# A change to a kernel

A Trainium2 kernel in raw Bass. Each change is traced through the code before it is run; then its result is given, and at the end why.

## The inputs

From the reference program:

~~~python
D_MODEL = 2048
BATCH = 1
SEQ = 256
DEPTH = 1
N_Q_HEADS = 16
N_KV_HEADS = 4
Q_GROUP = N_Q_HEADS // N_KV_HEADS
HEAD_DIM = 128
WINDOW = 128
BLOCK = 128
ATTN_WIDTH = N_Q_HEADS * HEAD_DIM
KV_WIDTH = N_KV_HEADS * HEAD_DIM
SSM_WIDTH = D_MODEL // 2
SSM_GROUP = 16
SSM_GROUPS = SSM_WIDTH // SSM_GROUP
SSM_STATE = 64
DT_MIN = 1e-3
DT_MAX = 1e-1
PEER_HEADS = 8
N_KEYS = 128
N_EXPERTS = N_KEYS * N_KEYS
PEER_QDIM = 256
PEER_HALF = PEER_QDIM // 2
PEER_TOPK = 16
PEER_TOKEN_BLOCK = 128
RMS_EPS = 1e-6
IN_WIDTH = ATTN_WIDTH + 2 * KV_WIDTH + SSM_WIDTH + 2 * D_MODEL
IN_SPLITS = (ATTN_WIDTH, ATTN_WIDTH + KV_WIDTH, ATTN_WIDTH + 2 * KV_WIDTH,
             ATTN_WIDTH + 2 * KV_WIDTH + SSM_WIDTH,
             ATTN_WIDTH + 2 * KV_WIDTH + SSM_WIDTH + D_MODEL)
MIX_WIDTH = D_MODEL
ATTN_WIDTH_2 = MIX_WIDTH // 2
REC_WIDTH = MIX_WIDTH - ATTN_WIDTH_2
N_ATTN_HEADS = 8
V_HEAD_DIM = ATTN_WIDTH_2 // N_ATTN_HEADS
QK_NOPE_DIM = 128
QK_ROPE_DIM = 64
Q_BLOCK = 128
def setup_inputs(seed=0):
    out = dict(first_inputs(seed))
    for name, value in second_inputs(seed + 1).items():
        if name != "x":
            out[name + "_2"] = value
    return out
def setup_inputs(seed=0):
    import zlib
    import numpy as np
    out = dict(_drawn_inputs(seed))
    spreads = {}
    factors = {'mix_norm_g': 3.569,
     'q_norm_g': 6.414,
     'k_norm_g': 6.442,
     'attn_sink': 3.943,
     'ssm_a_re': 64.0,
     'q_norm_g_2': 2.703,
     'k_head_norm_g_2': 2.68,
     'b_rgate_2': 6.192,
     'b_igate_2': 2.901,
     'ffn_norm_g_2': 7.547,
     'ssm_b_re': 2.902,
     'ssm_b_im': 2.893,
     'ssm_c_re': 2.805,
     'ssm_c_im': 2.923,
     'ffn_norm_g': 4.398,
     'conv_b_2': 3.257,
     'attn_out_norm_g_2': 2.903,
     'rec_out_norm_g_2': 2.909}
    for name, (base, spread) in spreads.items():
        noise = np.random.default_rng([zlib.crc32(name.encode()), seed]).standard_normal(out[name].shape)
        drawn = base * np.exp(spread * noise) if base else spread * noise
        out[name] = __import__('jax').numpy.asarray(drawn.astype(out[name].dtype))
    for name, factor in factors.items():
        out[name] = (out[name] * factor).astype(out[name].dtype)
    return out
~~~

## The kernel

This version passes the check below. Parts that the changes do not touch are left out, as marked.

~~~python
from contextlib import ExitStack
import numpy as np
import concourse.bass as bass
from concourse import mybir
F32 = mybir.dt.float32
I32 = mybir.dt.int32
U32 = mybir.dt.uint32
ALU = mybir.AluOpType
ACT = mybir.ActivationFunctionType
AX = mybir.AxisListType.X
ds = bass.ds
P = 128
# ... lines 13 to 19 left out
EPS = 1e-6
ROUND = 12582912.0
TWO_PI_BELOW = float(np.nextafter(np.float32(2 * np.pi), np.float32(0)))
HUGE = 1e30
NQ, NKV, HD, WINDOW = 16, 4, 128, 128
GQ = NQ // NKV
SSM_W = 1024
SSM_K = SSM_W // P
PAIRS = 4
NKEY, TOPK, PH = 128, 16, 8
UNITS = NT * PH
TOK_G = P // TOPK
GRP = P // TOK_G
RING = 8
GATHERS = 2 * UNITS * TOPK
DENSE = 32
SKIP = 32768
Q_LORA, KV_LORA, ROPE, NH2 = 512, 256, 64, 8
NOPE = 128
QKD = NOPE + ROPE
W_C = Q_LORA + KV_LORA + ROPE
REC = 1024
CONV = 4
LRU_C = 8.0
ROPE_THETA = 10000.0
PI_A, PI_B = 6.28125, 0.0019340515136718750
PI_C = float(2 * np.pi - PI_A - PI_B)
R_U, R_QKV, R_GATE, R_GLU, R_AO, R_WO, R_PQ = 0, 1, 4, 8, 10, 12, 14
R_IN2, R_MID, R_WO2, R_PQ2 = 16, 19, 20, 22
B_U, B_QKV, B_GLU, B_AO, B_WO, B_PQ = 0, 1, 8, 12, 14, 16
B_IN2, B_UQ, B_WO2, B_PQ2 = 20, 23, 27, 31
BC = 128
CHUNKS = 2 * PH
QUERY_SLOTS = (0, 1, 2, 3)
MORE_USES = (2, 2, 2, 2, -2, -2, -2, -2)
def uses(b, r):
    return r + MORE_USES[b] if isinstance(r, int) and r >= R_IN2 else r
def query_slot(i, r_pq):
    b = QUERY_SLOTS[i % 4]
# ... lines 59 to 64 stand in the diff
    def add(self, ins):
        ins.then_inc(self.sem, 1)
        self.n += 1
        return self.n
    def wait(self, upto=None):
        upto = self.n if upto is None else upto
        if upto:
            self.eng.wait_ge(self.sem, upto)
    def link(self, ins):
        self.add(ins)
        self.wait()
    def clear(self):
        self.wait()
# ... lines 78 to 91 stand in the diff
FIRST_UP = 169
NORM_2 = 269
def gate_batch_at(n):
    return GATE_AT.get(n)
def up_part_at(n):
    return min(max(n - FIRST_UP, 0) * 4 // 3, 4 * DENSE)
def two_blocks(nc, a, out):
    ctx = ExitStack()
    with ctx:
        def sb(name, cols, dt=F32):
            return ctx.enter_context(nc.sbuf_tensor(name, [P, cols], dt))
        def sem(name):
            return ctx.enter_context(nc.semaphore(name))
        wring = sb("wring", SLOTS * SLOT)
        big = sb("big", SLOTS * SLOT)
        xs = sb("xs", NT * D)
        hs = sb("hs", NT * D)
        ht = sb("ht", KD * T)
        sc = sb("sc", 7168)
        cn = sb("cn", 976)
        wslot = wring[:, :].rearrange("p (s c) -> p s c", s=SLOTS)
        gslot = big[:, :].rearrange("p (s c) -> p s c", s=SLOTS)
        x = xs[:, :].rearrange("p (t c) -> p t c", t=NT)
        h = hs[:, :].rearrange("p (t c) -> p t c", t=NT)
        hT = ht[:, :].rearrange("p (k n) -> p k n", k=KD)
        uT = hs[:, 0:2048].rearrange("p (k n) -> p k n", k=SSM_K)
        yT = hs[:, 2048:4096].rearrange("p (k n) -> p k n", k=SSM_K)
        proj = big[:, 0:14336].rearrange("p (t c) -> p t c", t=NT)
        C_K, C_V, C_GA, C_GB = 2048, 2560, 3072, 5120
        ident = cn[:, 0:128]
        iota_t = cn[:, 128:384]
        mask_b = cn[:, 384:386]
        mask_c = cn[:, 416:544]
        quarter = cn[:, 544:546]
        nslope = cn[:, 546:562]
        sink = cn[:, 562:578]
        nsink = cn[:, 578:594]
        ssm_d = cn[:, 594:602]
        stat = cn[:, 602:634]
# ... lines 131 to 212 left out
        turned = sem("indices_turned")
        stage_t_ready = sem("indices_by_row_ready")
        row_full = [sem(f"row_full{b}") for b in range(RING)]
        dots_done = sem("expert_dots")
        up_used = sem("up_rows_used")
        gelu_ready = sem("gelu_ready")
        wrep_ready = sem("weights_spread")
        v_done = sem("weights_turned")
# ... lines 221 to 273 left out
        def cut(base, sizes):
            at, res = base, []
# ... lines 276 to 324 left out
        d_idx, u_idx, gate_m = usub(rDI2), usub(rUI), sub(rGM)
# ... lines 326 to 329 left out
        w_blocks = sub(rBL).rearrange("p (b g c) -> p b g c", b=2, g=GRP)
# ... lines 331 to 477 left out
        def _(pool):
            st = Steps(pool, pls)
            st.add(pool.memset(ident, 0.0))
            st.add(pool.memset(cn[:, 384:546], 0.0))
            st.add(pool.memset(big[:, 16128:16384], 0.0))
            st.add(pool.memset(ones_c, 1.0))
            st.wait()
            st.add(pool.affine_select(out=ident, in_=ident, compare_op=ALU.not_equal, fill=1.0, base=0,
                                      pattern=[[-1, P]], channel_multiplier=1))
            st.link(pool.iota(iota_t, pattern=[[1, T]], base=0, channel_multiplier=0,
                             allow_small_or_imprecise_dtypes=True))
            for half in range(2):
                rows = slice(64 * half, 64 * half + 64)
                st.link(pool.memset(mask_b[rows, half:half + 1], 1.0))
                of_half = mask_c[rows, :].rearrange("p (q f c) -> p q f c", q=PAIRS, f=2)[:, :, half, :]
                st.link(pool.memset(of_half, 1.0))
            st.add(pool.memset(quarter[:, 1:2], 0.25))
            for i in range(NQ):
                st.add(pool.memset(nslope[:, i:i + 1], -float(2.0 ** (-8.0 * (i + 1) / NQ))))
            st.wait()
            pool.sem_inc(consts_ready, 1)
            with pool.Fori(0, SSM_K) as k:
                pool.wait_ge(bc_loaded, k * BC + BC)
                pool.wait_ge(bt_done, k + 1)
                for d in range(2):
                    for part in range(2):
                        pool.tensor_tensor(
                            b_pad[:, d, part], b_st[:, part, d].unsqueeze(2).broadcast_to([P, PAIRS, 2, 16]),
                            mask_b.unsqueeze(1).unsqueeze(3).broadcast_to([P, PAIRS, 2, 16]),
                            ALU.mult).then_inc(bpad_ready, 1)
            pool.wait_ge(y_evac, SSM_K + 1)
            st.link(pool.iota(dist, pattern=[[P, NT], [-1, T]], base=0, channel_multiplier=1,
                              allow_small_or_imprecise_dtypes=True))
            pool.sem_inc(dist_ready, 1)
            pool.wait_ge(dist_ready, 2)
            for sign in (1, -1):
                st.link(pool.affine_select(out=dist, in_=dist, compare_op=ALU.is_ge, fill=HUGE, base=WINDOW,
                                           pattern=[[-sign * P, NT], [sign, T]], channel_multiplier=-sign))
            pool.sem_inc(dist_ready, 1)
            def slot_free(layer, m):
                if m == 6:
                    pool.wait_ge(keys_evac, 4 * (layer + 1))
# ... lines 520 to 533 stand in the diff
                    out=gslot[:, m % RING, :], out_offset=None, in_=table[0],
                    in_offset=bass.IndirectOffsetOnAxis(ap=index, axis=0),
                    bounds_check=NKEY * NKEY - 1, oob_is_err=False).then_inc(row_full[m % RING], 16)
            def popularity_constants(layer):
                pool.wait_ge(h_ready, 2 * (layer + 1))
                st.add(pool.memset(ones_m, 1.0))
                st.add(pool.memset(below, 1.0))
                st.link(pool.iota(chan, pattern=[[0, 1]], base=0, channel_multiplier=1,
                                  allow_small_or_imprecise_dtypes=True))
                st.link(pool.affine_select(out=below, in_=below, compare_op=ALU.is_gt, fill=0.0, base=0,
                                           pattern=[[-1, P]], channel_multiplier=1))
# ... lines 545 to 557 stand in the diff
                            i = u * TOPK + k
                            fetch(layer, down_place(u, k), down, d_idx[:, i:i + 1])
            popularity_constants(0)
            gathers(0, a["peer_down"], a["peer_up"])
            pool.wait_ge(x_ready, 16)
            for i in range(ROPE // 2):
                st.add(pool.memset(inv_freq[:, i:i + 1], float(
                    np.float32(ROPE_THETA) ** np.float32(-i / np.float32(ROPE // 2)))))
            st.wait()
            pool.sem_inc(consts_ready, 1)
            pool.wait_ge(c_msq, 2)
            st.link(pool.memset(causal, 0.0))
            for lo in (0, 2 * P):
                st.link(pool.affine_select(out=causal[:, lo:lo + P], in_=causal[:, lo:lo + P], compare_op=ALU.is_ge,
                                           fill=-HUGE, base=0, pattern=[[-1, P]], channel_multiplier=1))
            pool.sem_inc(consts_ready, 1)
            popularity_constants(1)
            gathers(1, a["peer_u_2"], a["peer_v_2"])
        @block.tensor
        def _(pe):
            def dense_slot(b, r, lhs, used, kt=KD, w_cols=512):
                g, per = b // 4, kt // KS
                if b % per == 0 and used is not None:
                    pe.wait_ge(pair_evac[g if per == 4 else (b // 2) % 2], used)
                pair = g if per == 4 else (b // 2) % 2
                pe.wait_ge(wfull[b], uses(b, r) * 16 + 16)
                for kk in range(KS):
                    k = (b % per) * KS + kk
                    for t in range(NT):
                        mm = pe.matmul(dense_bank[2 * pair + t][:, 0:w_cols], lhs[:, k, t * P:(t + 1) * P],
                                       wslot[:, b, kk * w_cols:(kk + 1) * w_cols], start=(k == 0),
                                       stop=(k == kt - 1))
                mm.then_inc(wused[b], 1)
            def dense_slot_T(b, r, rhs, used):
                g = b // 4
                if b % 4 == 0 and used is not None:
                    pe.wait_ge(pair_evac[g], used)
                pe.wait_ge(wfull[b], uses(b, r) * 16 + 16)
                for kk in range(KS):
# ... lines 597 to 626 left out
            def slots_by_tile(bs, r, lhs, used, kt, bank):
                pe.wait_ge(pair_evac[bank // 2], used)
                for t in range(NT):
                    for b in bs:
# ... lines 631 to 638 left out
                        elif t:
# ... lines 640 to 820 left out
            def turn_early(n):
                pe.wait_ge(spread_ready, n + 1)
                pe.matmul(tb[0][:, 256:256 + GRP], sub(rCA)[:, 0:P], tok_div, start=True, stop=True).then_inc(turned, 1)
            def query_chunk(layer, r_pq, b_pq, i):
# ... lines 825 to 827 left out
                for part in range(4):
# ... lines 829 to 837 left out
                    elif i == 0:
# ... lines 839 to 841 left out
                    elif i == 1 and part < 2:
                        turn_keys(layer, part + 2)
                    elif part == (2 if i == 1 else 0):
                        key_scores(layer, b_pq, i - 1)
                    elif (i, part) == (6, 1):
# ... lines 847 to 849 left out
                    elif (i, part) == (9, 2):
                        sum_squares(layer, 1)
                    elif (i, part) == (10, 1):
                        turn_sums(layer)
                    elif (i, part) == (10, 3):
                        list_product(layer)
                    elif i in (12, 14) and part == 2:
                        turn_early(layer * UNITS + i // 2 - 6)
# ... lines 858 to 876 left out
            def up_part(layer, i):
                c, r = divmod(i, DENSE)
                m = i // 4
                if i == 0:
                    pe.wait_ge(dd_evac, (layer + 1) * (DENSE // 2))
                    pe.wait_ge(gate_evac, (layer + 1) * GRP)
# ... lines 883 to 891 left out
            def turn_indices(n):
                pe.wait_ge(spread_ready, n + 1)
                pe.matmul(turn_bank[:, 0:GRP], sub(rCA)[:, 0:P], tok_div, start=True, stop=True).then_inc(turned, 1)
            def turn_weights(n):
                pe.wait_ge(wrep_ready, n + 1)
                pe.matmul(turn_bank[:, GRP:2 * GRP], sub(rWR), tok_div, start=True, stop=True).then_inc(v_done, 1)
            def turn_selections(layer, t):
                pe.wait_ge(stage_t_ready, layer * UNITS + (t + 1) * PH)
                if t:
                    pe.wait_ge(gate_evac, layer * GRP + GRP // 2)
                for j in range(3):
                    tr = pe.transpose(gate_bank[:, j * P:(j + 1) * P], tok_sel[:, t, j, :], ident)
                tr.then_inc(sel_done, 1)
            def dense_gates(layer, hb):
                n, bank = layer * NT * GATE_N + hb, dense_out[hb // 2 % 2]
                pe.wait_ge(hot_ready, 2 * n + 2)
                if hb == 0:
                    pe.wait_ge(dd_evac, (layer + 1) * (DENSE // 2))
                if hb % GATE_N == 0:
                    pe.wait_ge(sel_ready, 2 * (layer * NT + hb // GATE_N + 1))
                if hb % 2 == 0 and n >= 4:
                    pe.wait_ge(gate_copied, n // 2 - 1)
                for j in range(GATE_T):
                    q, col = j % 4, (hb % 2 * 2 + j // 4) * P
                    mm = pe.matmul(bank[32 * q:32 * q + 32, col:col + P], hot_a[:, j, :], hot_b[:, j, :], start=True,
                                   stop=True, skip_group_check=True)
                mm.then_inc(hot_mm, 1)
            def turn_gates(layer, b):
                n = layer * GRP + b
                pe.wait_ge(gate_copied, n + 1)
                if n:
                    pe.wait_ge(gate_evac, n)
                for j in range(4):
                    tr = pe.transpose(gate_bank[:, j * P:(j + 1) * P], gate_sb[:, j * P:(j + 1) * P], ident)
                tr.then_inc(gate_done, 1)
            def row_sums(layer, u, g):
                m, j = up_place(u, g), g // 4
                if g == 0:
                    pe.wait_ge(stat_ready, layer * UNITS + u + 1)
                if u == PH and g % 4 == 0:
                    pe.wait_ge(acc_used, 32 * layer + 4 * (j + 1))
                pe.wait_ge(row_full[m % RING], 16 * (layer * (GATHERS // RING) + m // RING + 1))
                for q in range(4):
                    mm = pe.matmul(acc_bank[j][32 * q:32 * q + 32, :], w_blocks[:, u % 2, g, :],
                                   gslot[:, m % RING, q * 512:(q + 1) * 512], start=(u % PH == 0 and g % 4 == 0),
                                   stop=(u % PH == PH - 1 and g % 4 == 3), skip_group_check=True)
                mm.then_inc(up_used, 1)
            def expert_products(layer):
                base = layer * UNITS
# ... lines 941 to 946 stand in the diff
                        if u and g == 0:
                            turn_weights(base + u - 1)
                        if gate_batch_at(n - 1) is not None and gate_batch_at(n - 1) % 2:
                            turn_gates(layer, gate_batch_at(n - 1) // 2)
                        if gate_batch_at(n) is not None:
                            dense_gates(layer, gate_batch_at(n))
                        if turned_at(n) is not None:
# ... lines 954 to 965 stand in the diff
                            scaled_tile(2, 0, 2 * (n - NORM_2))
                            scaled_tile(2, 0, 2 * (n - NORM_2) + 1)
            peer_scores(0, R_PQ, B_PQ)
            expert_products(0)
            def lru_gates():
                pe.wait_ge(gates_loaded, 32)
                pe.wait_ge(xc_ready, 1)
                for hh in range(NH2):
                    if hh >= 2:
                        pe.wait_ge(gate_act, 2 * (hh - 1))
                    for g in range(2):
                        mm = pe.matmul(mb[hh % 2][:, g * T:(g + 1) * T], w_gates[:, g, hh, :], xcT[:, hh, :],
                                       start=(g == 0), stop=True, skip_group_check=True)
                    mm.then_inc(gate_mm, 1)
            def in2_tile(t, g):
                cols = 512 if g == 0 else W_C - 512
                for b in range(4 * g, 4 * g + 4):
                    pe.wait_ge(wfull[b], uses(b, R_IN2) * 16 + 16)
                    for kk in range(KS):
                        k = (b - 4 * g) * KS + kk
                        mm = pe.matmul(dense_bank[2 * g + t][:, 0:cols], hT[:, k, t * P:(t + 1) * P],
                                       wslot[:, b, kk * cols:(kk + 1) * cols], start=(k == 0), stop=(k == KD - 1))
                    if t:
                        mm.then_inc(wused[b], 1)
            pe.wait_ge(tb_evac, batches[0])
            pe.wait_ge(acc_used, 20)
            in2_tile(0, 0)
            pe.wait_ge(acc_used, 32)
            in2_tile(0, 1)
            for kk in range(4):
                scaled_tile(2, 1, kk)
            pe.wait_ge(par_loaded, 16 * 7)
            pe.transpose(mb[0][:, 0:80], par_rows, ident[0:80, 0:80]).then_inc(par_t, 1)
            pe.wait_ge(tb_evac, batches[0])
            for g in range(2):
                pe.wait_ge(pair_evac[g], 2 * B_IN2)
                in2_tile(1, g)
            for b in range(SLOTS):
                dense_slot_T(b, R_IN2 + 1, hT, 2 * (B_IN2 + 1))
# ... lines 1005 to 1091 left out
        def _(act):
# ... lines 1093 to 1219 left out
                    if u + 1 < UA:
                        exps(u + 1)
                    act.wait_ge(pt_done, j * UA + u + 1)
                    act.wait_ge(o_done, j * UA + u + 1)
                    act.activation(probT[:, u % 2].rearrange("p k n -> p (k n)"),
                                   pt_bank[:, 0:T], ACT.Copy).then_inc(pt_evac, 1)
                act.wait_ge(wused[4 * g + 3], r + 1)
                act.wait_ge(glu_used, used)
                for t in range(NT):
                    act.activation(glu_sg[:, t, :], dense_bank[2 + t][:, :], ACT.Sigmoid).then_inc(pair_evac[1], 1)
            with act.Fori(0, NKV // 2) as i:
                for g in range(2):
                    attention_head(i * 2 + g, g, i + R_GLU, i * 4 + g * 2 + 2)
            gate_sigmoid(C_GA)
            evac_tiles()
            def peer_soft(u, b):
                act.wait_ge(topk_v, u + 1)
                act.activation(sub(rGT)[:, b * TOPK:(b + 1) * TOPK], sub(rTP)[:, b * TOPK:(b + 1) * TOPK], ACT.Exp,
                               bias=sub(rSS)[:, b:b + 1], accum_out=sub(rSS)[:, 2 + b:3 + b]).then_inc(topk_e, 1)
            def peer_head(layer, g, keys, r_pq):
                act.dma_start(gain, g.partition_broadcast(P)).then_inc(gain_loaded, 16)
                for s in range(2):
                    act.dma_start(key_n[:, :, s, :], keys[s].rearrange("h k d -> k h d")).then_inc(keys_loaded, 16)
                norm_rms(1 + 2 * layer)
                for n in range(4):
                    act.wait_ge(keys_t, 4 * layer + n + 1)
                    act.activation(keyT[n // 2][:, n % 2 * 4:n % 2 * 4 + 4, :].rearrange("p j c -> p (j c)"),
                                   tb[n % 2][:, :], ACT.Copy).then_inc(keys_evac, 1)
                for i in range(CHUNKS):
                    b, r = query_slot(i, r_pq)
                    act.wait_ge(wused[b], r + 1)
                    if i >= 3:
                        act.wait_ge(sk_done, CHUNKS * layer + i - 2)
                    act.activation(pqT[:, i % 3, :], dense_bank[i % 4][:, 0:T], ACT.Copy).then_inc(
                        pair_evac[i % 4 // 2], 1)
                    act.wait_ge(sk_done, CHUNKS * layer + i + 1)
                    half, hd = QUERY_ORDER[i]
                    act.activation(score_of[:, :, hd, half, :],
# ... lines 1258 to 1263 stand in the diff
                               ACT.Gelu).then_inc(dd_evac, 1)
            def second_one_hots(layer, hb):
                n = layer * NT * GATE_N + hb
                t, c = hb // GATE_N, hb % GATE_N * GATE_T
                if hb % GATE_N == 0:
                    act.wait_ge(sel_ready, 2 * (layer * NT + t + 1))
                if n:
                    act.wait_ge(hot_mm, n)
                i2, gate, minus = ([row[:, c + i:c + i + 1] for i in range(GATE_T)]
                                   for row in (selT[:, t, 1], selT[:, t, 2], tok_sel[:, t, 0]))
                for i in range(GATE_T):
                    ins = act.activation(hot_b[:, i, :], iota_t[:, 0:P], ACT.Abs, scale=-1.0, bias=i2[i])
                st.link(ins)
                for i in range(GATE_T):
                    ins = act.activation(hot_b[:, i, :], hot_b[:, i, :], ACT.Relu, scale=minus[i], bias=gate[i])
                ins.then_inc(hot_ready, 1)
            def copy_gates(layer, b):
                n = layer * GRP + b
                act.wait_ge(hot_mm, 2 * n + 2)
                if n:
                    act.wait_ge(gate_done, n)
                act.activation(gate_sb, dense_out[b % 2][:, :], ACT.Copy).then_inc(gate_copied, 1)
            def row_gelu(n, b):
                act.wait_ge(dots_done, (n + 1) * TOPK)
                act.activation(sub(rGE)[:, b * TOPK:(b + 1) * TOPK], sub(rAC)[:, b * TOPK:(b + 1) * TOPK],
                               ACT.Gelu).then_inc(gelu_ready, 1)
# ... lines 1290 to 1297 stand in the diff
                            dense_gelu(layer, p)
                        if gate_batch_at(n) is not None and gate_batch_at(n) % 2:
# ... lines 1300 to 1306 stand in the diff
            for name in ("conv_w_2", "conv_b_2", "b_rgate_2", "b_igate_2", "lru_lambda_2", "attn_out_norm_g_2",
                         "rec_out_norm_g_2"):
                src = (a[name][0].rearrange("j (k p) -> (j k) p", p=P) if name == "conv_w_2"
                       else a[name][0].rearrange("(k p) -> k p", p=P))
                n = src.shape[0]
                act.dma_start(par_rows[rows:rows + n, :], src).then_inc(par_loaded, 16)
                rows += n
            norm_rms(2)
            act.wait_ge(x_ready, 16)
            for dst, name in ((g_cq, "q_norm_g_2"), (g_ckv, "kv_norm_g_2"), (g_qh, "q_head_norm_g_2"),
                              (g_kh, "k_head_norm_g_2")):
                act.dma_start(dst, a[name][0].partition_broadcast(P)).then_inc(rope_loaded, 16)
            act.dma_start(pos_i, a["positions_2"][0].rearrange("(t p) -> p t", p=P),
                          allow_slow_non_contiguous=True).then_inc(rope_loaded, 16)
            act.wait_ge(tb_evac, batches[0])
            for g, name in enumerate(("w_rgate_2", "w_igate_2")):
                act.dma_start(w_gates[:, g], a[name][0].rearrange("h i j -> i h j")).then_inc(gates_loaded, 16)
            act.wait_ge(ang_ready, 1)
            act.activation(trig, ang, ACT.Sin, scale=TWO_PI_BELOW).then_inc(trig_ready, 1)
            act.wait_ge(par_ready, 1)
            act.activation(lp[:, 0:8], lam, ACT.Abs).then_inc(lam_act, 1)
            act.wait_ge(lam_act, 1)
            act.activation(lp[:, 8:16], lp[:, 0:8], ACT.Exp, scale=-1.0).then_inc(lam_act, 1)
            for g in range(2):
                n = 512 if g == 0 else W_C - 512
                dense_evac(R_IN2, g, c2, g * 512, n)
            act.wait_ge(c_msq, 1)
            act.activation(stat[:, 20:24], stat[:, 16:20], ACT.Sqrt).then_inc(c_rms, 1)
            def evac_T(r, g, dst):
                act.wait_ge(wused[4 * g + 3], uses(4 * g + 3, r) + 1)
                for c in range(2):
                    act.activation(dst[:, 4 * g + 2 * c:4 * g + 2 * c + 2, :],
                                   dense_bank[2 * g + c][:, :].rearrange("p (k n) -> p k n", k=2),
                                   ACT.Copy).then_inc(pair_evac[g], 1)
            evac_T(R_IN2 + 1, 0, xrT)
            evac_T(R_IN2 + 1, 1, xrT)
            evac_T(R_IN2 + 2, 0, ygT)
            for hh in range(NH2):
                act.wait_ge(gate_mm, hh + 1)
# ... lines 1346 to 1424 left out
        def _(v):
# ... lines 1426 to 1690 left out
            def choose_keys(layer, u, s):
                val, iu = sub(rV), usub(rIU)
                src, alt = kscore[:, u * 256 + s * P:u * 256 + (s + 1) * P], sub(rW2)[:, s * P:(s + 1) * P]
                c = 16 * s
                if u < PH:
                    v.wait_ge(sk_evac, CHUNKS * layer + QUERY_ORDER.index((s, u)) + 1)
                st.link(v.max(val[:, c:c + 8], src))
                st.add(v.max_index(iu[:, c:c + 8], val[:, c:c + 8], src))
                st.link(v.match_replace(alt, val[:, c:c + 8], src, -HUGE))
                st.link(v.max(val[:, c + 8:c + 16], alt))
                st.link(v.max_index(iu[:, c + 8:c + 16], val[:, c + 8:c + 16], alt))
# ... lines 1702 to 1725 left out
            def choose_pairs(u):
                val, cand = sub(rV), sub(rCA)
                b = u % 2
                c3 = cand.rearrange("p (a b) -> p a b", a=TOPK)
                st.link(v.tensor_tensor(c3, val[:, 0:16].unsqueeze(2).broadcast_to([P, 16, 16]),
                                        val[:, 16:32].unsqueeze(1).broadcast_to([P, 16, 16]), ALU.add))
                top = sub(rTP)[:, b * TOPK:(b + 1) * TOPK]
                pos = usub(rPU)
                st.link(v.max(top[:, 0:8], cand))
                st.add(v.max_index(pos[:, 0:8], top[:, 0:8], cand))
                st.link(v.match_replace(sub(rCB), top[:, 0:8], cand, -HUGE))
                st.link(v.max(top[:, 8:16], sub(rCB)))
                v.tensor_scalar(sub(rSS)[:, b:b + 1], top[:, 0:1], -1.0, None, ALU.mult).then_inc(topk_v, 1)
                st.link(v.max_index(pos[:, 8:16], top[:, 8:16], sub(rCB)))
# ... lines 1740 to 1782 left out
            def decode(unit, u):
                decode_rows(unit, u)
                decode_gates(unit, u)
            def collect(unit, u):
                v.wait_ge(turned, unit + 1)
                rows = tb[0][:, 256:256 + GRP] if u < 2 else turn_bank[:, 0:GRP]
                v.tensor_copy(u_idx[:, u * GRP:(u + 1) * GRP], rows).then_inc(stage_t_ready, 1)
            def row_dot(layer, u, k):
                m, n = down_place(u, k), (layer * UNITS + u) * TOPK + k
                if n:
                    v.wait_ge(dots_done, n)
                v.wait_ge(row_full[m % RING], 16 * (layer * (GATHERS // RING) + m // RING + 1))
                i = u % 2 * TOPK + k
                v.tensor_tensor_reduce(dot_out, gslot[:, m % RING, :], h[:, u // PH, :], 1.0, 0.0, ALU.mult, ALU.add,
                                       sub(rAC)[:, i:i + 1]).then_inc(dots_done, 1)
            def spread_weights(n, u):
                b = u % 2
                v.wait_ge(gelu_ready, n + 1)
                st.link(v.tensor_tensor(sub(rWT), gate_m[:, u * TOPK:(u + 1) * TOPK],
                                        sub(rGE)[:, b * TOPK:(b + 1) * TOPK], ALU.mult))
                v.tensor_tensor(sub(rWR).rearrange("p (i k) -> p i k", i=TOK_G),
                                sub(rWT).unsqueeze(1).broadcast_to([P, TOK_G, TOPK]),
                                tok_mod.unsqueeze(2).broadcast_to([P, TOK_G, TOPK]),
                                ALU.mult).then_inc(wrep_ready, 1)
            def weight_blocks(n, u):
                if n >= 2:
                    v.wait_ge(up_used, (n - 1) * GRP)
                v.wait_ge(v_done, n + 1)
                v.tensor_tensor(
                    w_blocks[:, u % 2].rearrange("p (q r) c -> p q r c", q=4),
                    turn_bank[:, GRP:2 * GRP].rearrange("p (q r) -> p q r", q=4).unsqueeze(3)
                    .broadcast_to([P, 4, 4, 32]),
                    col_mask.unsqueeze(1).broadcast_to([P, 4, 4, 32]), ALU.mult).then_inc(stat_ready, 1)
            def add_row_sums(layer, t, j):
                rows = slice(32 * j, 32 * j + 32)
                v.wait_ge(up_used, (layer * UNITS + t * PH + PH - 1) * GRP + 4 * j + 4)
# ... lines 1819 to 1834 left out
            def first_one_hots(layer, hb):
                n = layer * NT * GATE_N + hb
                t, c = hb // GATE_N, hb % GATE_N * GATE_T
                if hb % GATE_N == 0:
                    v.wait_ge(sel_ready, 2 * (layer * NT + t + 1))
                if n:
                    v.wait_ge(hot_mm, n)
                v.tensor_tensor(hot_a, selT[:, t, 0, c:c + GATE_T].unsqueeze(2).broadcast_to([P, GATE_T, DENSE]),
                                dense_keys.unsqueeze(1).broadcast_to([P, GATE_T, DENSE]),
                                ALU.is_equal).then_inc(hot_ready, 1)
            def take_gates(layer, b):
                v.wait_ge(gate_done, layer * GRP + b + 1)
                if b == 0:
                    v.wait_ge(dd_evac, (layer + 1) * (DENSE // 2))
                w = dense_w[:, :, b * 16:(b + 1) * 16]
                v.tensor_tensor(w, gate_bank[:, 0:16 * DENSE].rearrange("p (n r) -> p r n", r=DENSE), w,
                                ALU.mult).then_inc(gate_evac, 1)
            def peer_units(layer):
                base = layer * UNITS
                if layer == 0:
                    add_eps()
                v.wait_ge(h_ready, 2 * (layer + 1))
                for s in range(2):
                    choose_keys(layer, 0, s)
                choose_pairs(0)
                decode_rows(base, 0)
                square_scores(layer, 0)
                for k in range(EARLY_DOTS):
                    row_dot(layer, 0, k)
                square_scores(layer, 1)
                rank_keys(layer)
                row_dot(layer, 0, EARLY_DOTS)
                list_keys(layer)
                decode_gates(base, 0)
                for s in range(2):
                    choose_keys(layer, 1, s)
                collect(base, 0)
                choose_pairs(1)
# ... lines 1873 to 1889 stand in the diff
                                choose_keys(layer, ahead, part // 2)
                            elif part == 4:
                                choose_pairs(ahead)
                            elif part == 6:
                                decode(base + ahead, ahead)
                        if n in (85, 135):
                            take_selections(layer, int(n == 135))
                        hb = gate_batch_at(n - 2)
                        if hb is not None and hb % (16 // GATE_T) == 16 // GATE_T - 1:
                            take_gates(layer, hb // (16 // GATE_T))
                        if gate_batch_at(n + 1) is not None:
                            first_one_hots(layer, gate_batch_at(n + 1))
                        if u in (PH, UNITS) and k % 4 == 0 and k:
                            add_row_sums(layer, u // PH - 1, k // 4 - 1)
                        if u == PH + 1 and k == 0:
                            add_row_sums(layer, 0, 3)
                        for c in range(4):
                            if up_part_at(n - 1) < DENSE * (c + 1) <= up_part_at(n):
                                add_dense(layer, c)
                        if layer == 0 and n == NORM_2 - 1:
                            squares_of(0, 0, D).then_inc(squares_ready, 1)
# ... lines 1911 to 1918 stand in the diff
                v.wait_ge(x_dense, 8 * (layer + 1))
            peer_units(0)
            v.sem_inc(x_ready, 16)
            squares_of(1, 0, D).then_inc(squares_ready, 1)
            row_scales(2, 1)
            take_tile(2, 1)
            v.wait_ge(rope_loaded, 16 * 5)
            v.wait_ge(consts_ready, 2)
            st.link(v.tensor_copy(pos_f, pos_i))
            a0, a1, n0 = ang[:, 0], ang[:, 1], rnd[:, 0]
            for t in range(NT):
                st.add(v.tensor_scalar(a0[:, t, :], inv_freq, pos_f[:, t:t + 1], None, ALU.mult))
            st.wait()
            st.link(v.tensor_scalar(n0, a0, float(1 / (2 * np.pi)), None, ALU.mult))
            st.link(v.tensor_scalar(n0, n0, ROUND, -ROUND, ALU.add, ALU.add))
            for part in (PI_A, PI_B, PI_C):
                st.link(v.scalar_tensor_tensor(a0, n0, -part, a0, ALU.mult, ALU.add))
            st.link(v.tensor_scalar(a0, a0, float(1 / (2 * np.pi)), None, ALU.mult))
            st.link(v.tensor_scalar(a1, a0, 0.25, None, ALU.add))
            st.link(v.tensor_scalar(rnd, ang, ROUND, -ROUND, ALU.add, ALU.add))
            v.tensor_tensor(ang, ang, rnd, ALU.subtract).then_inc(ang_ready, 1)
            v.wait_ge(par_t, 1)
            v.tensor_copy(par[:, 0:80], mb[0][:, 0:80]).then_inc(par_ready, 1)
            v.wait_ge(lam_act, 2)
            e_, z_ = lp[:, 8:16], lp[:, 16:24]
            st.link(v.tensor_scalar(z_, e_, 2.0, None, ALU.add))
            st.link(v.reciprocal(z_, z_))
            st.link(v.tensor_tensor(z_, z_, e_, ALU.mult))
            st.link(v.tensor_tensor(lp[:, 0:8], z_, z_, ALU.mult))
            st.link(v.tensor_scalar(neg_c, lp[:, 0:8], 1 / 17, 1 / 15, ALU.mult, ALU.add))
            for odd in (13, 11, 9, 7, 5, 3, 1):
                st.link(v.tensor_tensor(neg_c, neg_c, lp[:, 0:8], ALU.mult))
                st.link(v.tensor_scalar(neg_c, neg_c, 1 / odd, None, ALU.add))
            st.link(v.scalar_tensor_tensor(neg_c, neg_c, 2.0, z_, ALU.mult, ALU.mult))
            st.link(v.tensor_scalar(e_, lam, -1.0, 0.0, ALU.mult, ALU.max))
            st.link(v.tensor_tensor(neg_c, neg_c, e_, ALU.add))
            v.tensor_scalar(neg_c, neg_c, -LRU_C, None, ALU.mult).then_inc(lam_dve, 1)
            for g in range(2):
                v.wait_ge(pair_evac[g], 2 * B_IN2 + 2)
# ... lines 1958 to 2119 left out
def kernel(**inputs):
# ... lines 2121 to 2124 left out
    for tail, down, up in (("", "peer_down", "peer_up"), ("_2", "peer_u_2", "peer_v_2")):
        d, u = given[down][0], given[up][0]
# ... lines 2127 to 2141 left out
~~~

## The check

Each version is built for the chip and then run in the instruction-level simulator with its race detector on. The run must end, and the outputs must be finite and agree with the reference within bounds. A version can fail by a data race, a semaphore race, a deadlock, NaN or inf, wrong values, a read of memory that it has not written, or a refusal by the build. The simulator fills memory that was never written with NaN and refuses most reads of bytes that still belong to an earlier tile.

## Change 1, to the kernel above

~~~diff
--- before.py
+++ after.py
@@ -59,6 +59,7 @@
     return b, uses(b, r_pq) + i // 4
 QUERY_ORDER = [(0, 0), (1, 0)] + [(half, hd) for half in range(2) for hd in range(1, PH)]
 EARLY_DOTS = 11
+LEAD = 2
 class Steps:
     def __init__(self, eng, sem):
         self.eng, self.sem, self.n = eng, sem, 0
@@ -78,14 +79,14 @@
         self.eng.sem_clear(self.sem)
         self.n = 0
 def down_place(u, k):
-    return TOPK + (u - 1) * 2 * TOPK + 2 * k + 1 if u else k
+    return (LEAD + 2 * (u - LEAD)) * TOPK + 2 * k + 1 if u >= LEAD else u * TOPK + k
 def up_place(u, g):
-    return TOPK + u * 2 * TOPK + 2 * g if u < UNITS - 1 else GATHERS - TOPK + g
+    return (LEAD + 2 * u) * TOPK + 2 * g if u < UNITS - LEAD else GATHERS - (UNITS - u) * TOPK + g
 def quarter_at(n):
     return min(4 + max(n - TOPK, 0) * 3 // 2, 4 * DENSE)
 def turned_at(n):
     u, g = divmod(n, GRP)
-    return 2 * u + g // 8 if u and g % 8 == 7 and 2 * u + g // 8 < UNITS else None
+    return 2 * u + 1 + g // 8 if u and g % 8 == 7 and 2 * u + 1 + g // 8 < UNITS else None
 GATE_T = 8
 GATE_N = P // GATE_T
 GATE_AT = {101 + 2 * i: i for i in range(GATE_N)} | {136 + 2 * i: GATE_N + i for i in range(GATE_N)}
@@ -520,14 +521,15 @@
                 m -= RING
                 if m < 0:
                     return
-                if m < TOPK:
+                ahead = LEAD * TOPK
+                if m < ahead:
                     pool.wait_ge(dots_done, layer * UNITS * TOPK + m + 1)
-                elif m >= GATHERS - TOPK:
-                    pool.wait_ge(up_used, layer * UNITS * GRP + m - (GATHERS - TOPK) + (UNITS - 1) * GRP + 1)
-                elif (m - TOPK) % 2 == 0:
-                    pool.wait_ge(up_used, layer * UNITS * GRP + (m - TOPK) // 2 + 1)
+                elif m >= GATHERS - ahead:
+                    pool.wait_ge(up_used, layer * UNITS * GRP + m - GATHERS + UNITS * GRP + 1)
+                elif (m - ahead) % 2 == 0:
+                    pool.wait_ge(up_used, layer * UNITS * GRP + (m - ahead) // 2 + 1)
                 else:
-                    pool.wait_ge(dots_done, layer * UNITS * TOPK + TOPK + (m - TOPK) // 2 + 1)
+                    pool.wait_ge(dots_done, layer * UNITS * TOPK + ahead + (m - ahead) // 2 + 1)
             def fetch(layer, m, table, index):
                 slot_free(layer, m)
                 pool.indirect_dma_start(
@@ -545,13 +547,13 @@
                 pool.sem_inc(pop_const, 1)
             def gathers(layer, down, up):
                 base = layer * UNITS
-                for u in range(UNITS + 1):
+                for u in range(UNITS + LEAD):
                     for k in range(TOPK):
-                        if u:
+                        if u >= LEAD:
                             if k == 0:
-                                pool.wait_ge(stage_t_ready, base + u)
-                            i = (u - 1) * GRP + k
-                            fetch(layer, up_place(u - 1, k), up, u_idx[:, i:i + 1])
+                                pool.wait_ge(stage_t_ready, base + u - LEAD + 1)
+                            i = (u - LEAD) * GRP + k
+                            fetch(layer, up_place(u - LEAD, k), up, u_idx[:, i:i + 1])
                         if u < UNITS:
                             if k == 0:
                                 pool.wait_ge(stage_ready, base + u + 1)
@@ -941,6 +943,7 @@
                 pe.wait_ge(stage_t_ready, base + 2)
                 for i in range(quarter_at(0)):
                     down_quarter(layer, i)
+                turn_indices(base + 2)
                 for u in range(UNITS + 1):
                     for g in range(GRP):
                         n = u * GRP + g
@@ -954,12 +957,12 @@
                             turn_indices(base + turned_at(n))
                         if n in (84, 134):
                             turn_selections(layer, int(n == 134))
+                        if u:
+                            row_sums(layer, u - 1, g)
                         for i in range(quarter_at(n), quarter_at(n + 1)):
                             down_quarter(layer, i)
                         for i in range(up_part_at(n), up_part_at(n + 1)):
                             up_part(layer, i)
-                        if u:
-                            row_sums(layer, u - 1, g)
                         if layer == 0 and n in (NORM_2, NORM_2 + 1):
                             if n == NORM_2:
                                 pe.wait_ge(du_evac, 8)
@@ -1258,6 +1261,8 @@
                                    mb[i % 2][:, 0:T].rearrange("p (t c) -> p t c", t=NT), ACT.Copy).then_inc(sk_evac, 1)
                     if i in (3, 13):
                         peer_soft(layer * UNITS + i // 8, i // 8)
+                    if i == 15:
+                        peer_soft(layer * UNITS + 2, 0)
             def dense_gelu(layer, p):
                 act.wait_ge(sdn_used, layer * DENSE + 2 * p + 2)
                 act.activation(dense_w[:, 2 * p:2 * p + 2, :].rearrange("p r n -> p (r n)"), dense_out[p % 2][:, :],
@@ -1290,8 +1295,9 @@
             def peer_units(layer):
                 base = layer * UNITS
                 for u in range(UNITS):
+                    row_gelu(base + u, u % 2)
                     for k in range(TOPK):
-                        n, ahead = u * TOPK + k, 2 * u + k // 8
+                        n, ahead = u * TOPK + k, 2 * u + 1 + k // 8
                         if k % 8 == 4 and u and ahead < UNITS:
                             peer_soft(base + ahead, ahead % 2)
                         for p in range(max(quarter_at(n - 2), 0) // 8, max(quarter_at(n - 1), 0) // 8):
@@ -1300,7 +1306,6 @@
                             copy_gates(layer, gate_batch_at(n) // 2)
                         if gate_batch_at(n + 1) is not None:
                             second_one_hots(layer, gate_batch_at(n + 1))
-                    row_gelu(base + u, u % 2)
             peer_head(0, a["ffn_norm_g"][0], (a["peer_sub_keys_1"][0], a["peer_sub_keys_2"][0]), R_PQ)
             peer_units(0)
             rows = 0
@@ -1873,17 +1878,24 @@
                 decode(base + 1, 1)
                 for k in range(EARLY_DOTS + 1, TOPK):
                     row_dot(layer, 0, k)
+                for s in range(2):
+                    choose_keys(layer, 2, s)
+                collect(base + 1, 1)
+                choose_pairs(2)
+                decode(base + 2, 2)
                 for u in range(UNITS + 1):
                     for k in range(TOPK):
                         n = u * TOPK + k
-                        if 0 < u < UNITS:
-                            row_dot(layer, u, k)
+                        if u + 1 < UNITS:
+                            row_dot(layer, u + 1, k)
                         if u and k == 0:
                             weight_blocks(base + u - 1, u - 1)
-                        ahead, part = 2 * u + k // 8, k % 8
-                        if n == 4:
-                            collect(base + 1, 1)
-                        if part == 4 and 3 <= ahead <= UNITS:
+                        if u < UNITS and k == 8:
+                            spread_weights(base + u, u)
+                        ahead, part = 2 * u + 1 + k // 8, k % 8
+                        if n == 10:
+                            collect(base + 2, 2)
+                        if part == 4 and 4 <= ahead <= UNITS:
                             collect(base + ahead - 1, ahead - 1)
                         if u and ahead < UNITS:
                             if part in (0, 2):
@@ -1911,8 +1923,6 @@
                             row_scales(2, 0)
                         elif layer == 0 and n == NORM_2 + 1:
                             take_tile(2, 0)
-                    if u < UNITS:
-                        spread_weights(base + u, u)
                     st.clear()
                 add_row_sums(layer, 1, 3)
                 v.wait_ge(x_rows, 32 * (layer + 1))
~~~

### Trace

1. Hunks, in order.
- `LEAD = 2`; `down_place`, `up_place` renumber the ring positions 0..511; `turned_at` moves one unit later.
- `slot_free`, `gathers`: waits on `dots_done`, `up_used`, `stage_t_ready`; the up rows trail by two units.
- PE: `turn_indices(base + 2)` before the loop (`turn_bank`, `turned`); `row_sums` now precedes `down_quarter` and `up_part`.
- ACT: `peer_soft` for unit 2 at chunk 15; `row_gelu` at the head of each unit.
- DVE: unit 2 is selected before the loop, `row_dot` runs one unit ahead, `spread_weights` moves to `k == 8`, `collect` moves, and `ahead` shifts by one.

2. Ring numbering. With UNITS 16, TOPK and GRP 16, GATHERS is 512. Downs of units 0 and 1 take 0..31. Unit 2 takes 33, 35, ..., 63 and unit 15 takes 449..479 odd. Ups of unit 0 take 32..62 even, unit 13 takes 448..478, unit 14 takes 480..495, unit 15 takes 496..511. Every position occurs once. Pool iteration 2 issues up(0,k), then down(2,k), so positions rise in order. Iterations 16 and 17 issue only ups 14 and 15. Closed by `if u < UNITS:`.

3. Does `slot_free` wait for the right consumer? Previous position 31 gives dots 32. Position 32 gives up count 1, 33 gives dots 33, 478 gives up 224, 479 gives dots 256. Position 480 gives 480-512+256+1 = 225, the first row sum of unit 14. All match.

4. Can the ring of eight deadlock? In DVE loop u, `row_dot(u+1,k)` needs up(u-1,k-4) freed, that is PE step g = k-4 of the same u. PE g=7 then does `turn_indices(2u+1)`, which needs `decode` at DVE k=6; that trip's dot needs only PE g=2. PE g=15 needs `decode` at k=14, whose dot needs g=10. `weight_blocks(u)` at u+1, k=0 needs `turn_weights(u)` after PE's g=15; up(u-1,15) needs only dots up to k=10. For the first trip, up(0,0) needs `stage_t_ready` 1, and `row_sums(0,0)` needs `weight_blocks(0)` at u=1, k=0, while position 40 is the first to need that row sum. No cycle.

5. Unit 2 before the loop. `choose_keys(2)` waits `sk_evac` 4 and 11, `collect(1)` needs `turn_early(1)` at chunk 14, and `choose_pairs(2)` raises `topk_v` to base+3, which ACT awaits at chunk 15. `decode` can then get its exponentials. PE's early turn waits `spread_ready` base+3. None of these needs PE's main loop, so the chain ends. The allocation of `turn_bank` is left out; DVE's early list work has ended by the `stage_t_ready` wait that precedes the new turn.

6. Is scratch `rCA` overwritten while PE reads it? It holds the candidates and the spread indices. `choose_pairs(2)` follows `collect(1)`; `choose_pairs(3)` at u=1, k=4 follows `collect(2)` at n=10; `choose_pairs(4)` at u=1, k=12 follows `collect(3)` in the same part. Each `collect` waits `turned`. The last is `collect(15)` at u=7, k=12, where ahead = 16. Closed.

7. The pairs indexed by u%2. `row_dot(u+1)` overwrites the half of `rAC` read by `row_gelu(u-1)`; `spread_weights(u-1)` at the earlier k=8 already waited on `gelu_ready`. `row_gelu(u)` waits for all dots of unit u, done in DVE loop u-1, after the older `rGE` half was read at u-2. `rWR` is rewritten at u, k=8, after `weight_blocks(u-1)` waited on `v_done`. Closed.

8. The bank `turn_bank` carries indices in columns 0:16 and weights in 16:32, so PE writes and DVE reads share a bank and all its partitions. Does every write stay ordered against the reads? The old order gives a baseline: `spread_weights` ended a unit, after that unit's `collect`, so `turn_weights` came after the read; the next unit's `weight_blocks` waited `v_done` before the next `collect`.

9. New order for u = 1..6. `turn_weights(u)` follows `turn_indices(2u+2)` on PE, which waits on `decode(2u+2)` at DVE k=14. That is after `collect(2u+1)` at k=12. `collect(2u+2)` follows `weight_blocks(u)`, which waits `v_done`. Ordered.

10. New order for u = 0. DVE does `if u < UNITS and k == 8: spread_weights(base + u, u)` at n=8 and `if n == 10: collect(base + 2, 2)` two dots later. PE has finished `turn_indices(base+2)`. During u=0 `quarter_at` stays 4, there are no row sums or gate batches, and `up_part_at` is 0. PE therefore reaches `turn_weights(base+0)`, whose sole wait is `wrep_ready` 1, raised at DVE n=8. It writes `turn_bank[:, GRP:2 * GRP]`. `collect` reads `turn_bank[:, 0:GRP]` after waiting only `turned` base+3. Does any line order the two? `v_done` is not awaited until `weight_blocks(0)` at n=16, and PE waits on no `stage_t_ready` from unit 2. No printed line does.

11. The end of the index turns repeats it. `turned_at` yields 15 at PE u=7, g=7 and nothing at g=15. `turn_weights(7)` needs `wrep_ready` base+8, raised at DVE u=7, k=8, while `collect(15)` is at k=12. Row sum (6,15) at position 254 follows gather 253, which waits for the dot of unit 8 at k=10. That gives k=10 before PE arrives, not k=12. The remaining gap is DVE dots 11 and 12 against a gather, so an actual meeting is possible.

12. Weight of this. The columns differ, so no index value is overwritten, and clearing bits leaves data in place. The Trainium skill's PSUM page says a PE write and a VectorE read collide on one bank and quadrant even at disjoint columns, and that the guard must go by bank. At u=0 the matmul probably finishes during the ninth dot, so a checker that needs overlap in time, or the same bytes, may stay silent.

13. Other places. `turn_selections` for tile 1 at n=134 follows `collect(15)`. `row_sums` ahead of `up_part` only delays dense parts, whose DVE consumer is a trip later. `w_blocks` reuse keeps its `up_used` wait.

14. Weighing. Ring, counts and buffer pairs close. The fault met first is the unordered PE write and DVE read of `turn_bank` at u=0, again at u=7. The lack of order holds on every schedule; whether it is reported depends on bank-level checking. The forecast is a PSUM bank race, with a pass quite possible.

Verdict before the run: it fails with a data race (chance of passing: 42 in 100).

### Result

The version failed with a data race.

~~~text
PsumBankConflict: PSUM bank conflict (core 0): DVE READ(bank6) and the earlier PE WRITE(bank6) both use PSUM bank 6, partitions 0-31, and nothing orders them: the earlier instruction is PE instruction #1923 and engine DVE is only synchronized with PE instructions through #1922.
Prior Instruction I-12047 :  PE Matmult wait:S[weights_spread]>=1 out=[dt.float32@bank6_set+16:[[512, 128], [1, 16]]] in=[dt.float32@cn_set+760:[[976, 128], [1, 16]], dt.float32@sc_set+1128:[[7168, 128], [1, 128]]] start_tensor_calc=True stop_tensor_calc=True tile_size=(128, 128) tile_position=(0, 0)  update:S[weights_turned]++1
Current Instruction I-22758 : DVE TensorCopy wait:S[indices_turned]>=3 out=[dt.uint32@sc_set+1544:[[7168, 128], [1, 16]]] in=[dt.float32@bank6_set:[[512, 128], [1, 16]]]  update:S[indices_by_row_ready]++1
~~~

## Trying a fix

Step 10 found it: PE write I-12047 waits weights_spread>=1, and DVE read I-22758 waits indices_turned>=3 without waiting for weights_turned, both on bank 6. Letting the read precede `spread_weights` of unit 0 would order the two. Restoring the old trip, `n == 4`, supplies that order without adding a wait.

~~~diff
--- before.py
+++ after.py
@@ -1894,5 +1894,5 @@
                             spread_weights(base + u, u)
                         ahead, part = 2 * u + 1 + k // 8, k % 8
-                        if n == 10:
+                        if n == 4:
                             collect(base + 2, 2)
                         if part == 4 and 4 <= ahead <= UNITS:
~~~

`collect(base + 2, 2)` now finishes before the `wrep_ready` increment behind which `turn_weights(base)` writes. Its turn precedes PE's loop, so the earlier wait closes no cycle. At u=7, `dense_gates` at n=127 waits for the DVE one-hots of n=126, after `collect(15)` at n=124, so `turn_weights(7)` is already ordered. The risk is a later conflict or scratch reuse in left-out lines, hidden by the early stop; a pass is more likely than not. Chance of passing: 75 in 100.

The patched version passed the check.

The run confirms that moving `collect(base + 2, 2)` ahead of `spread_weights` ends the reported conflict and that nothing hidden behind it fails this check; the patched version was not run on a chip. It cures the fault. DVE now awaits the turn before the dots of trips 5 to 10. Mending PE instead, with a wait for `stage_t_ready` at base + 3 before `turn_weights(base)`, would also order them.

## Why change 1 failed

The rule that decides is the one on the Trainium skill's PSUM page: guard by bank and quadrant, disjoint columns included. Before the change, `spread_weights` ended the unit, after its collects, and the next `weight_blocks` awaited `v_done` before the next collect.

On a chip the read would usually come two dots later. If PE is late, however, `turn_indices(base + 2)` and the weight matmul run back to back as DVE wakes, and the PSUM page gives an error status and wrong reads for such an overlap (not run).

The trace in hindsight. Step 10 decided it, with the exact pair and the missing wait.

Step 11 claims a repeat at the end of the index turns, but PE reaches `turn_weights(7)` at n=128, after `dense_gates` batch 13 at n=127. That batch waits for `hot_ready` at 28, which needs DVE's `first_one_hots` at n=126, after `collect(15)` at n=124. So unit 7 was ordered, and step 14's "again at u=7" falls with it. The patched version leaves unit 7 as it was and passes, which agrees.

Step 12 left open that a checker "may stay silent"; the message shows it judges by bank and ordering, not by bytes. Its finishing time was a guess. The ring and semaphore counts of steps 2 to 5 recompute correctly.

To carry over. When a semaphore-raising step moves earlier past a PSUM read on its own engine, check whether the released matmul writes the same bank and quadrant, even in other columns; before claiming a second instance, walk every wait PE meets on the way, including those of unrelated work.
